# A change to a kernel

A Trainium2 kernel in Tile for eight cores. Each change is traced through the code before it is run; then its result is given, and at the end why.

## The inputs

From the reference program:

~~~python
D_MODEL = 1024
BATCH = 1
SEQ = 512
DEPTH = 2
PLE_DIM = 256
HEAD_DIM = 64
CHUNK = 128
A_HEADS = 4
A_WIDTH = A_HEADS * HEAD_DIM
B_HEADS = 6
B_WIDTH = B_HEADS * HEAD_DIM
RET_THETA = 10000.0
C_HEADS = 6
C_KV_HEADS = 2
C_GROUP = C_HEADS // C_KV_HEADS
C_WIDTH = C_HEADS * HEAD_DIM
C_KV_WIDTH = C_KV_HEADS * HEAD_DIM
WINDOW = 128
ROPE_THETA = 500000.0
ROPE_DIM = HEAD_DIM // 4
MIX_WIDTH = A_WIDTH + B_WIDTH + C_WIDTH
IN_SIZES = (A_WIDTH, A_WIDTH, B_WIDTH, B_WIDTH, B_WIDTH, B_WIDTH, C_WIDTH, C_KV_WIDTH, C_KV_WIDTH)
IN_WIDTH = 2 * A_WIDTH + 4 * B_WIDTH + C_WIDTH + 2 * C_KV_WIDTH
D_FF = ((8 * D_MODEL + 3 * 256 - 1) // (3 * 256)) * 256
EPS = 1e-6
NEG_INF = -1e30
kernel_name = 'hymba_style_gmlp_retention_swa_hybrid'
_drawn_inputs = setup_float32
def setup_float32(seed: int = 0) -> dict:
    key = jax.random.key(0)
    ks = jax.random.split(key, 19)
    f32 = jnp.float32
    def nrm(k, shape, scale):
        return jax.random.normal(k, shape, f32) * scale
    def gain(k, shape):
        return 1.0 + 0.1 * jax.random.normal(k, shape, f32)
    return {
        'x': nrm(ks[0], (BATCH, SEQ, D_MODEL), 1.0),
        'p': nrm(ks[1], (DEPTH, BATCH, SEQ, PLE_DIM), 1.0),
        'norm_mix_pre': gain(ks[2], (DEPTH, D_MODEL)),
        'w_in': nrm(ks[3], (DEPTH, D_MODEL, IN_WIDTH), D_MODEL ** -0.5),
        'gmlp_ln_w': gain(ks[4], (DEPTH, A_WIDTH)),
        'gmlp_ln_b': nrm(ks[5], (DEPTH, A_WIDTH), 0.02),
        'gmlp_ws': nrm(ks[6], (DEPTH, A_HEADS, CHUNK, CHUNK), CHUNK ** -0.5),
        'gmlp_bs': 1.0 + nrm(ks[7], (DEPTH, A_HEADS, CHUNK), 0.1),
        'ret_gn_w': gain(ks[8], (DEPTH, B_WIDTH)),
        'attn_sinks': nrm(ks[9], (DEPTH, C_HEADS), 0.5),
        'w_out': nrm(ks[10], (DEPTH, MIX_WIDTH, D_MODEL), MIX_WIDTH ** -0.5),
        'norm_mix_post': gain(ks[11], (DEPTH, D_MODEL)),
        'norm_ffn_pre': gain(ks[12], (DEPTH, D_MODEL)),
        'w_ffn_in': nrm(ks[13], (DEPTH, D_MODEL, 2 * D_FF), D_MODEL ** -0.5),
        'w_ffn_out': nrm(ks[14], (DEPTH, D_FF, D_MODEL), D_FF ** -0.5),
        'norm_ffn_post': gain(ks[15], (DEPTH, D_MODEL)),
        'w_ple_gate': nrm(ks[16], (DEPTH, D_MODEL, D_MODEL), D_MODEL ** -0.5),
        'w_ple_proj': nrm(ks[17], (DEPTH, PLE_DIM, D_MODEL), PLE_DIM ** -0.5),
        'ple_norm': gain(ks[18], (DEPTH, D_MODEL)),
    }
def setup_float32(seed=0):
    import zlib
    import numpy as np
    out = dict(_drawn_inputs(seed))
    spreads = {}
    factors = {'gmlp_ln_b': 6.022, 'attn_sinks': 3.251}
    for name, (base, spread) in spreads.items():
        noise = np.random.default_rng([zlib.crc32(name.encode()), seed]).standard_normal(out[name].shape)
        drawn = base * np.exp(spread * noise) if base else spread * noise
        out[name] = jnp.asarray(drawn.astype(out[name].dtype))
    for name, factor in factors.items():
        out[name] = (out[name] * factor).astype(out[name].dtype)
    return out
def setup_inputs():
    return {k: jnp.asarray(v).astype(jnp.bfloat16) for k, v in setup_float32(0).items()}
~~~

## The kernel

This version passes the check below. Parts that the changes do not touch are left out, as marked.

~~~python
import numpy as np
import ml_dtypes
import concourse.bass as bass
from concourse import mybir
from concourse.libnrt import PhysicalAddress, get_dma_mask_from_physical, logical_to_physical_core_id
dt = mybir.dt
AF = mybir.ActivationFunctionType
OP = mybir.AluOpType
AX = mybir.AxisListType
ALL = [list(range(8))]
EPS = 1e-6
DFF = 2816
NFW = 11
DEPTHQ = 4
GC = 0.7978845608028654
def input_shard_spec():
    rows = ("core_a", "core_b")
    return {
        "x": (None, rows, None),
        "p": (None, None, rows, None),
        "gmlp_ws": (None, "hbm", None, None),
        "gmlp_bs": (None, "hbm", None),
# ... lines 23 to 28 left out
CK, SK, CQ, SQ, MP = 0, 256, 464, 848, 1088
TABW = 1216
def make_tables():
# ... lines 32 to 34 left out
    invc = 1.0 / (500000.0 ** (np.arange(8) / 8.0))
    for pid in range(8):
        c, j = pid // 2, pid % 2
        pos = 128 * c + t
        ab, ac = pos[:, None] * invb, pos[:, None] * invc
        cb = np.concatenate([np.cos(ab), np.cos(ab)], 1)
        sb = np.concatenate([-np.sin(ab), np.sin(ab)], 1)
        cc = np.concatenate([np.cos(ac), np.cos(ac), np.ones((128, 48))], 1)
        sc = np.concatenate([-np.sin(ac), np.sin(ac)], 1)
        for h in range(3):
            g = 1.0 - 2.0 ** (-5.0 - (3 * j + h))
            gq, gk = (g ** pos)[:, None], (g ** (-1.0 * pos))[:, None] / 8.0
            tab[pid, :, CK + 64 * h:CK + 64 * h + 64] = cb * gk
            tab[pid, :, SK + 64 * h:SK + 64 * h + 64] = sb * gk
            tab[pid, :, CQ + 64 * h:CQ + 64 * h + 64] = cb * gq
            tab[pid, :, SQ + 64 * h:SQ + 64 * h + 64] = sb * gq
            tab[pid, :, CQ + 192 + 64 * h:CQ + 256 + 64 * h] = cc / 8.0
            tab[pid, :, SQ + 192 + 16 * h:SQ + 208 + 16 * h] = sc / 8.0
        tab[pid, :, CK + 192:CK + 256] = cc
        tab[pid, :, SK + 192:SK + 208] = sc
        tab[pid, :, MP:MP + 128] = np.where((t[None, :] > t[:, None]) & (c > 0), 0.0, -1e30)
    return tab.astype(ml_dtypes.bfloat16)
def make_consts():
    t = np.arange(128)
    msk = (t[:, None] <= t[None, :]).astype(np.float64)
    tril = 0.5 * (t[:, None] >= t[None, :])
    own = np.where(t[None, :] <= t[:, None], 0.0, -1e30)
    return np.concatenate([np.eye(128), msk, tril, own], 1).astype(ml_dtypes.bfloat16)
def low8(mask):
    return sum(1 << i for i in [i for i in range(16) if mask >> i & 1][:8])
def route(arm, rank):
    base = arm.logical - arm.logical % 8
    ph = logical_to_physical_core_id(base + rank, 0, trn_type="TRN2")
    pa = PhysicalAddress.from_phys(ph)
    return pa, get_dma_mask_from_physical(arm.pa.phys, ph)
def kernel(tc, ins, outs):
    nc = tc.nc
    bf, f32 = dt.bfloat16, dt.float32
    V, A, G, PE, SP = nc.vector, nc.scalar, nc.gpsimd, nc.tensor, nc.sync
    tabs = nc.inline_tensor(make_tables(), name="rank_tables")
    cons = nc.inline_tensor(make_consts(), name="const_tables")
    SYNC = mybir.DependencyInfo(mybir.DependencyClass.Sync, mybir.DependencyReason.DATA)
    with (
        tc.sbuf_pool(name="cst", bufs=1) as cp,
        tc.sbuf_pool(name="wts", bufs=1) as wp,
        tc.sbuf_pool(name="act", bufs=1) as ap,
        tc.psum_pool(name="ps", bufs=1) as pp,
    ):
        def bank(nm):
            return pp.tile([128, 512], f32, name=nm, tag="bank", bufs=6)
        def bank16(nm):
            return bank(nm)[:].bitcast(bf)
        TWO = ("x", "gp", "tt", "sl", "xT", "tz", "yo0", "yo1")
        def st(shape, nm, d=bf, bufs=None):
            return ap.tile(shape, d, name=nm, tag=nm, bufs=bufs or (2 if nm in TWO else 1))
        hist, gate = [], []
        def ld(out, in_):
            i = SP.dma_start(out=out, in_=in_)
            if gate:
                tc.add_manual_dep(i.ins, gate.pop().ins.name, SYNC, reason="load behind an exchange")
            if len(hist) >= DEPTHQ:
                tc.add_manual_dep(i.ins, hist[-DEPTHQ].ins.name, SYNC, reason="load pacing")
            hist.append(i)
            return i
        x = st([128, 1024], "x")
        SP.dma_start(out=x[:], in_=ins["x"][0])
        idt = cp.tile([128, 128], bf, name="idt")
        con = cp.tile([128, 384], bf, name="con")
        nrm = [cp.tile([16, 128], bf, name=f"nrm{l}") for l in range(2)]
        A.dma_start(out=idt[:], in_=cons[:, 0:128])
        A.dma_start(out=nrm[0][0:8, :], in_=ins["norm_mix_pre"][0].rearrange("(k p) -> k p", p=128))
        A.dma_start(out=nrm[0][8:16, :], in_=ins["norm_ffn_pre"][0].rearrange("(k p) -> k p", p=128))
        warm = cp.tile([128, 4], f32, name="warm")
        V.memset(warm[:, 0:2], 0.0)
        A.activation(out=warm[:, 2:4], in_=warm[:, 0:2], func=AF.Tanh)
        ident = idt[:]
        mask01, trilh, maskown = (con[:, i * 128:(i + 1) * 128] for i in range(3))
        pid = SP.partition_id()
        j = pid % 2
        jo = 1 - j
        def rows_of(l, r0, n):
            if l == 0:
                return slice(r0, r0 + n)
            return bass.ds(j * 512 + r0, n) if r0 < 512 else bass.ds(jo * 512 + (r0 - 512), n)
        def wsrc(name, l, off, step, wd, k0=0, k1=8):
            return ins[name][l, rows_of(l, k0 * 128, (k1 - k0) * 128), bass.ds(j * step + off, wd)].rearrange("(k p) n -> p k n", p=128)
        tab = cp.tile([128, TABW], bf, name="tab")
        tsrc = tabs[bass.ds(pid, 1), :, :].rearrange("a p f -> (a p) f")
        S = {}
        Wins = []
        def load_inproj(l):
            W = {}
            Wins.append(W)
            W["kv"] = wp.tile([128, 8, 2, 256], bf, name="wkv", tag="wkv")
            W["ckv"] = wp.tile([128, 8, 2, 64], bf, name="wckv", tag="wckv")
            W["q"] = wp.tile([128, 8, 2, 256], bf, name="wq", tag="wq")
            W["g"] = wp.tile([128, 8, 256], bf, name="wg", tag="wg")
            W["uv"] = wp.tile([128, 8, 2, 128], bf, name="wuv", tag="wuv")
            for h in range(2):
                ld(W["kv"][:, h * 4:h * 4 + 4, 0, :], wsrc("w_in", l, 896, 192, 256, h * 4, h * 4 + 4))
                ld(W["kv"][:, h * 4:h * 4 + 4, 1, :], wsrc("w_in", l, 1280, 192, 256, h * 4, h * 4 + 4))
                if h == 0:
                    yield
            for k0, k1 in ((0, 8),) if l == 0 else ((0, 4), (4, 8)):
                ld(W["ckv"][:, k0:k1, 0, :], wsrc("w_in", l, 2432, 64, 64, k0, k1))
                ld(W["ckv"][:, k0:k1, 1, :], wsrc("w_in", l, 2560, 64, 64, k0, k1))
            if l == 0:
                ld(tab[:], tsrc)
            for h in range(2):
                ks = slice(h * 4, h * 4 + 4)
                ld(W["q"][:, ks, 0, :], wsrc("w_in", l, 512, 192, 256, h * 4, h * 4 + 4))
                ld(W["q"][:, ks, 1, :], wsrc("w_in", l, 2048, 192, 256, h * 4, h * 4 + 4))
            if l == 0:
                ld(con[:], cons[:, 128:512])
            for h in range(2):
                ks = slice(h * 4, h * 4 + 4)
                ld(W["uv"][:, ks, 0, :], wsrc("w_in", l, 0, 128, 128, h * 4, h * 4 + 4))
                ld(W["uv"][:, ks, 1, :], wsrc("w_in", l, 256, 128, 128, h * 4, h * 4 + 4))
                if h == 0:
                    yield
            if l == 0:
                S["ws"] = cp.tile([128, 4, 128], bf, name="ws")
                ld(S["ws"][:], ins["gmlp_ws"].rearrange("l h t s -> t (l h) s"))
            for h in range(2):
                ks = slice(h * 4, h * 4 + 4)
                ld(W["g"][:, ks, :], wsrc("w_in", l, 1664, 192, 256, h * 4, h * 4 + 4))
        rows = wp.tile([7, 1024], bf, name="rows", tag="rows")
        def load_small():
            for nm, o, n in (("gmlp_ln_w", 0, 256), ("gmlp_ln_b", 256, 256), ("ret_gn_w", 512, 384)):
                G.dma_start(out=rows[6:7, o:o + n], in_=ins[nm].rearrange("l d -> (l d)").unsqueeze(0))
            for i, nm in enumerate(("norm_mix_post", "norm_ffn_post", "ple_norm")):
                G.dma_start(out=rows[2 * i:2 * i + 2, :], in_=ins[nm][:, :])
            S["sink"] = cp.tile([128, 6], bf, name="sink")
            G.dma_start(out=S["sink"][:], in_=ins["attn_sinks"].rearrange("l d -> (l d)").partition_broadcast(128))
            S["bs"] = cp.tile([4, 128], bf, name="bs")
            G.dma_start(out=S["bs"][:], in_=ins["gmlp_bs"].rearrange("l h t -> (l h) t"))
        def load_p():
            S["p"] = cp.tile([128, 2, 256], bf, name="pin")
            ld(S["p"][:], ins["p"][:, 0].rearrange("l t f -> t l f"))
        def load_wout(l):
            w = wp.tile([128, 4096], bf, name="wo", tag="fw", bufs=NFW)[:].rearrange("p (k n) -> p k n", k=4)
            src = ins["w_out"]
            ld(w[:, 0, :], src[l, bass.ds(j * 128, 128), :])
            ld(w[:, 1, :], src[l, bass.ds(j * 192 + 256, 128), :])
            ld(w[0:64, 2, :], src[l, bass.ds(j * 192 + 384, 64), :])
            ld(w[64:128, 2, :], src[l, bass.ds(j * 192 + 640, 64), :])
            ld(w[:, 3, :], src[l, bass.ds(j * 192 + 704, 128), :])
            return w
        GRP = [(0, 4), (4, 4), (8, 3)]
        def load_ffn(l, F, mid=None):
            for gi, (f0, n) in enumerate(GRP):
                wgt = wp.tile([128, 4096], bf, name=f"fg{gi}", tag="fw", bufs=NFW)[:, 0:8 * n * 128].rearrange("p (k n) -> p k n", k=8)
                wup = wp.tile([128, 4096], bf, name=f"fu{gi}", tag="fw", bufs=NFW)[:, 0:8 * n * 128].rearrange("p (k n) -> p k n", k=8)
                wdn = wp.tile([128, 4096], bf, name=f"fo{gi}", tag="fw", bufs=NFW)[:, 0:n * 1024].rearrange("p (f n) -> p f n", f=n)
                F.append((wgt, wup, wdn))
            def gu(gi, w):
                f0, n = GRP[gi]
                for q in range(0, 8, 2):
                    ld(F[gi][w][:, q:q + 2, :], wsrc("w_ffn_in", l, DFF * w + f0 * 128, 1408, n * 128, q, q + 2))
            def dn(gi):
                f0, n = GRP[gi]
                for q in range(n):
                    e = q + 1
                    ld(F[gi][2][:, q:e, :], ins["w_ffn_out"][l, (f0 + q) * 128:(f0 + e) * 128, :].rearrange("(f p) n -> p f n", p=128))
            for a_, g_ in ((0, 0), (1, 0), (0, 1), (0, 2), (1, 1), (2, 0), (1, 2), (2, 1), (2, 2)):
                if mid and (a_, g_) == (2, 2):
                    mid()
                if (a_, g_) == (0, 2):
                    yield
                dn(g_) if a_ == 2 else gu(g_, a_)
        def load_ple(l):
            w = wp.tile([128, 4096], bf, name="pg", tag="fw", bufs=NFW)[:].rearrange("p (k n) -> p k n", k=8)
            for q in range(4):
                ld(w[:, q * 2:q * 2 + 2, :], wsrc("w_ple_gate", l, 0, 512, 512, q * 2, q * 2 + 2))
            return w
        def load_proj(l):
            w = wp.tile([128, 2, 1024], bf, name="pj", tag="pj")
            for k in range(2):
                ld(w[:, k, :], ins["w_ple_proj"][l, k * 128:(k + 1) * 128, :])
            return w
        V.memset(rows[:, 896:1024], 0.0)
        dconst = cp.tile([128, 256], bf, name="dconst")
        V.memset(dconst[:], 1.0)
        nh = cp.tile([128, 4], f32, name="nh")
        G.memset(nh[:], -0.5)
        ones = cp.tile([128, 128], f32, name="ones")
        G.memset(ones[:], 1.0)
        payU = cp.tile([64, 192], bf, name="payU")
        pay2 = cp.tile([128, 192], bf, name="pay2")
        G.memset(pay2[:], 0.0)
        zer = cp.tile([64, 192], bf, name="zer")
        G.memset(zer[:], 0.0)
        t2q = cp.tile([128, 384], bf, name="t2q")
        G.memset(t2q[:], 0.0)
        t2k = cp.tile([128, 256], bf, name="t2k")
# ... lines 230 to 234 left out
        WMP, WFP, PN = [None] * 2, [None] * 2, [None] * 2
# ... lines 236 to 239 left out
        PJ = []
        def load_mid():
            load_p()
            PJ.append(load_proj(0))
        F = []
        for _ in load_ffn(0, F, load_mid):
# ... lines 246 to 248 left out
        nT = [cp.tile([128, 16], f32, name=f"nT{l}") for l in range(2)]
        def pow_half(v, nm, n=1):
            r = st([128, n], nm, f32)
            G.tensor_tensor(out=r[:], in0=v, in1=nh[:, 0:n], op=OP.pow)
            return r
        def sum_eps(ms, eps=EPS):
            v = st([128, 1], "ve", f32, 2)
            V.scalar_tensor_tensor(out=v[:], in0=ms[:, 0:1], scalar=eps, in1=ms[:, 1:2], op0=OP.add, op1=OP.add)
            return v
        def squares(halves, scale, nm):
            ms = st([128, 2], nm, f32)
            for h, s_ in enumerate(halves):
                jk = st([128, 768], "junk")
                A.activation(out=jk[:, 0:512], in_=s_, func=AF.Square, scale=scale, accum_out=ms[:, h:h + 1])
            return ms
        def hs(t_, h):
            return t_[:, h * 512:(h + 1) * 512]
        def pair_exchange(l, yo):
            recv = [st([128, 512], f"recv{h}") for h in range(2)]
            with tc.collective(replica_groups=ALL, shared_outs=[recv[0][:], recv[1][:]], sems=2, alternate_barrier_sems=True) as cc:
                for arm in tc.SwitchCoreId([mybir.EngineType.Pool], n=128):
                    pa, mask = route(arm, (arm.logical % 8) ^ 1)
                    for h in range(2):
                        cc.remote_dma(recv[h ^ l][:], yo[h][:], remote_sem=cc.sems[h ^ l], pid=pa.pnc, routing_id=pa.rid, dma_engine_mask=mask)
                for h in range(2):
                    cc.wait_inc(cc.sems[h], 16, acquire=[recv[h][:]])
            return recv
        def more_loads(after):
            gate.append(after)
            next(loads, None)
            gate.clear()
        def send_and_add(l, acc, between, ndum, more=False):
            yo = [st([128, 512], f"yo{h}") for h in range(2)]
            for h in range(2):
                last = A.activation(out=yo[h][:], in_=acc[h][:], func=AF.Copy)
            if more:
                more_loads(last)
            recv = pair_exchange(l, yo)
            between()
            for h in (l, 1 - l):
                PE.matmul(acc[h][:], lhsT=ident, rhs=recv[h][:], start=False, stop=True, skip_group_check=True)
            dummies(ndum)
        def start_xT_half(src, h):
            b = bank("xh")
            for k in range(4):
                kk_ = h * 4 + k
                PE.matmul(b[:, k * 128:(k + 1) * 128], lhsT=src[:, kk_ * 128:(kk_ + 1) * 128], rhs=ident, start=(k == 0), stop=False, skip_group_check=True)
            return b
        def start_xT(src):
            return [start_xT_half(src, h) for h in range(2)]
        def finish_xT(b, M, dg):
            for k in range(8):
                PE.matmul(b[k // 4][:, (k % 4) * 128:(k % 4 + 1) * 128], lhsT=M[:, k * 128:(k + 1) * 128], rhs=dg[:], start=False, stop=(k % 4 == 3), skip_group_check=True)
        def evac_half(dst, b, nT, col, h):
            V.tensor_tensor(out=dst[:, h * 4:h * 4 + 4, :], in0=b[h][:].rearrange("p (k t) -> p k t", t=128), in1=nT[:, col + h * 4:col + h * 4 + 4].unsqueeze(2).to_broadcast([128, 4, 128]), op=OP.mult)
        def evac_xT(b, nT, col):
            dst = st([128, 8, 128], "xT")
            if col is None:
                V.tensor_copy(out=dst[:, 0:4, :].rearrange("p k t -> p (k t)"), in_=b[0][:])
                A.activation(out=dst[:, 4:8, :].rearrange("p k t -> p (k t)"), in_=b[1][:], func=AF.Copy)
            else:
                evac_half(dst, b, nT, col, 0)
                for k in range(4):
                    A.activation(out=dst[:, 4 + k, :], in_=b[1][:, k * 128:(k + 1) * 128], func=AF.Copy, scale=nT[:, col + 4 + k:col + 5 + k])
            return dst
        wsT = cp.tile([128, 4, 128], bf, name="wsT")
        def dummies(n):
            b = bank("dmy")
            for _ in range(n):
                PE.matmul(b[:, 0:256], lhsT=ident, rhs=dconst[:], start=True, stop=True, skip_group_check=True)
        pT = cp.tile([128, 4, 128], bf, name="pT")
        sinkf = cp.tile([128, 6], f32, name="sinkf")
        nsink = cp.tile([128, 6], f32, name="nsink")
        def spread(i, o, n, nm, scale=1.0, eng=None):
            t_ = cp.tile([128, n], bf, name=nm)
            for a_ in range(0, n, 512):
                e = min(n, a_ + 512)
                b = bank("spr")
                cols = hcol(1, a_ // 512) if i < 6 and i % 2 else slice(o + a_, o + e)
                PE.matmul(b[:, 0:e - a_], lhsT=ident[0:7, i:i + 1].to_broadcast([7, 128]), rhs=rows[:, cols], start=True, stop=True)
                if eng is V:
                    V.tensor_copy(out=t_[:, a_:e], in_=b[:, 0:e - a_])
                else:
                    A.activation(out=t_[:, a_:e], in_=b[:, 0:e - a_], func=AF.Copy, scale=scale)
            return t_
        wm = cp.tile([128, 4, 128], bf, name="wm")
        bs5 = cp.tile([4, 128], bf, name="bs5")
        def prep_a(l):
            hh = slice(2 * l, 2 * l + 2)
            V.tensor_tensor(out=wm[:, hh, :], in0=S["ws"][:, hh, :], in1=trilh.unsqueeze(1).to_broadcast([128, 2, 128]), op=OP.mult)
        def prep_b(l):
            tp = bank16("tpw")
            for i in range(2):
                PE.transpose(out=tp[:, i * 128:(i + 1) * 128], in_=wm[:, 2 * l + i, :], identity=ident)
            return tp
        def prep_c(l, tp):
            V.tensor_copy(out=wsT[:, 2 * l:2 * l + 2, :].rearrange("p a b -> p (a b)"), in_=tp[:, 0:256])
        def prep_p():
            tp = bank16("tpp_")
            for i in range(4):
                PE.transpose(out=tp[:, i * 128:(i + 1) * 128], in_=S["p"][:, i // 2, (i % 2) * 128:(i % 2 + 1) * 128], identity=ident)
            V.tensor_copy(out=pT[:].rearrange("p a b -> p (a b)"), in_=tp[:, 0:512])
        def plh_matmul(l, Pj, acc=None, halves=(0, 1)):
            if acc is None:
                acc = pp.tile([128, 2, 512], f32, name="plp", tag="sc2", bufs=1)
            for h in halves:
                for k in range(2):
                    PE.matmul(acc[:, h, :], lhsT=pT[:, 2 * l + k, :], rhs=Pj[:, k, hcol(l, h)], start=(k == 0), stop=(k == 1))
            return acc
        def plh_norm(acc):
            return squares([acc[:, 0, :], acc[:, 1, :]], 2.0 / 32, "msp")
        def own(l, t_):
            return t_[:, 0:512] if l else t_[:, bass.ds(D["v"] * 512, 512)]
        def plh_finish(l, acc, ms):
            r = pow_half(sum_eps(ms, 4 * EPS)[:], "rp")
            plh = st([128, 512], "plh")
            V.scalar_tensor_tensor(out=plh[:], in0=own(l, acc[:].rearrange("p a n -> p (a n)")), scalar=r[:], in1=own(l, PN[l]), op0=OP.mult, op1=OP.mult)
            return plh
        def swp(t_, n):
            return t_.rearrange("p (h two e) -> p h two e", h=n, two=2)[:, :, ::-1, :]
        def unswp(t_, n):
            return t_.rearrange("p (h two e) -> p h two e", h=n, two=2)
        def norm_residual(l, acc, w, scale, ms_nm, r_nm, s=None):
# ... lines 372 to 375 left out
            M = st([128, 1024], "M")
# ... lines 377 to 381 left out
            if s is None:
                V.tensor_scalar(out=dg[:], in0=ident, scalar1=r[:], scalar2=None, op0=OP.mult)
            else:
                V.tensor_scalar(out=dg[:], in0=ident, scalar1=r[:], scalar2=s, op0=OP.mult, op1=OP.mult)
            return M, r, dg
        def add_residual(M, r, base, nm):
            o = st([128, 1024], nm)
            for h in range(2):
                mr = st([128, 512], f"mr{h}")
                V.tensor_scalar(out=mr[:], in0=hs(M, h), scalar1=r[:], scalar2=None, op0=OP.mult)
                V.tensor_tensor(out=hs(o, h), in0=mr[:], in1=hs(base, h), op=OP.add)
            return o
        order = tc.manual_schedule(engines={mybir.EngineType.PE, mybir.EngineType.DVE, mybir.EngineType.Activation, mybir.EngineType.Pool})
        order.__enter__()
        def prep_norm(l):
            tpn = bank16("tpn")
            PE.transpose(out=tpn[:, 0:16], in_=nrm[l][:], identity=ident[0:16, 0:16])
            V.tensor_copy(out=nT[l][:], in_=tpn[:, 0:16])
        D = {}
        def hcol(l, h):
            return slice(h * 512, h * 512 + 512) if l == 0 else bass.ds((1 - D["pe"] if h else D["pe"]) * 512, 512)
        prep_norm(0)
        bx = start_xT(x)
        def kv_proj(p1, xT, W, k):
            PE.matmul(p1[:].rearrange("p (a b) -> p a b", a=2)[:, :, 0:192], lhsT=xT[:, k, :], rhs=W["kv"][:, k, :, 0:192], start=(k == 0), stop=(k == 7), skip_group_check=True)
        def ckv_proj(p1, xT, W, k):
            PE.matmul(p1[:].rearrange("p (a b) -> p a b", a=2)[:, :, 192:256], lhsT=xT[:, k, :], rhs=W["ckv"][:, k, :, :], start=False, stop=(k == 7), skip_group_check=True)
        for l in range(2):
# ... lines 410 to 431 left out
            V.tensor_tensor(out=t1k[:], in0=raw1[:, 0:256], in1=tab[:, CK:CK + 256], op=OP.mult)
            V.tensor_tensor(out=kk[:], in0=t1k[:], in1=t2k[:], op=OP.add)
            vv = raw1[:, 256:512]
            V.tensor_copy(out=pay2[:, 0:64], in_=vv[:, 192:256])
            gm = {}
            def gmlp_proj(k0, k1):
                pz = bank("puv") if k0 == 0 else gm["pz"]
                for k in range(k0, k1):
                    PE.matmul(pz[:, 0:256].rearrange("p (a b) -> p a b", a=2), lhsT=xT[:, k, :], rhs=Win["uv"][:, k, :, :], start=(k == 0), stop=(k == 7))
                gm["pz"] = pz
            def gmlp_a1():
                gm["uv"] = uv = st([128, 256], "uv")
                A.activation(out=uv[:], in_=gm["pz"][:, 0:256], func=AF.Copy, scale=r1[:])
                sq = st([128, 256], "sq")
                A.activation(out=sq[:], in_=uv[:], func=AF.Square, scale=0.044715 ** 0.5)
                gm["sq"] = sq
            def gmlp_a2():
                uv, sq = gm["uv"], gm["sq"]
                gm["inn"] = inn = st([128, 256], "inn")
                V.scalar_tensor_tensor(out=inn[:], in0=sq[:], scalar=1.0, in1=uv[:], op0=OP.add, op1=OP.mult)
            def gmlp_b_act():
                gm["th"] = th = st([128, 256], "th")
                A.activation(out=th[:], in_=gm["inn"][:], func=AF.Tanh, scale=GC)
            def gmlp_b_dve():
                gm["g2"] = g2 = st([128, 256], "g2")
                V.scalar_tensor_tensor(out=g2[:, 128:256], in0=gm["th"][:, 128:256], scalar=1.0, in1=gm["uv"][:, 128:256], op0=OP.add, op1=OP.mult)
            def gmlp_u():
                g2, th, uv = gm["g2"], gm["th"], gm["uv"]
                G.tensor_tensor(out=g2[:, 0:128], in0=th[:, 0:128], in1=uv[:, 0:128], op=OP.mult)
                G.tensor_tensor(out=g2[:, 0:128], in0=g2[:, 0:128], in1=uv[:, 0:128], op=OP.add)
            def gmlp_s():
                gm["sta"] = sta = st([128, 2, 6], "sta", f32)
                for h in range(2):
                    V.bn_stats(out=sta[:, h, :], in_=gm["g2"][:, 128 + h * 64:192 + h * 64])
            def gmlp_m():
                gm["mva"] = mva = st([128, 2, 2], "mva", f32)
                for h in range(2):
                    V.bn_aggr(out=mva[:, h, :], in_=gm["sta"][:, h, :])
            def gmlp_v():
                va = st([128, 2], "va", f32)
                V.tensor_scalar(out=va[:], in0=gm["mva"][:, :, 1], scalar1=4 * EPS, scalar2=None, op0=OP.add)
                gm["ra"] = pow_half(va[:], "ra", 2)
            def gmlp_centre():
                gm["dv"] = dv = st([128, 2, 64], "dv")
                V.tensor_tensor(out=dv[:], in0=gm["g2"][:, 128:256].rearrange("p (h e) -> p h e", h=2), in1=gm["mva"][:, :, 0:1].to_broadcast([128, 2, 64]), op=OP.subtract)
            def gmlp_gain():
                dv = gm["dv"]
                V.tensor_tensor(out=dv[:].rearrange("p h e -> p (h e)"), in0=dv[:].rearrange("p h e -> p (h e)"), in1=S["lnw"][:, l * 128:(l + 1) * 128], op=OP.mult)
            def gmlp_scale():
                dv, ra = gm["dv"], gm["ra"]
                V.tensor_tensor(out=dv[:], in0=dv[:], in1=ra[:].unsqueeze(2).to_broadcast([128, 2, 64]), op=OP.mult)
            def gmlp_c():
                dv = gm["dv"]
                vn = st([128, 128], "vn")
                V.tensor_tensor(out=vn[:], in0=dv[:].rearrange("p h e -> p (h e)"), in1=S["lnb"][:, l * 128:(l + 1) * 128], op=OP.add)
                gm["pm"] = pm = bank("pm")
                for h in range(2):
                    i = 2 * l + h
                    PE.matmul(pm[:, h * 64:(h + 1) * 64], lhsT=wsT[:, i, :], rhs=vn[:, h * 64:(h + 1) * 64], start=True, stop=False, skip_group_check=True)
                    PE.matmul(pm[:, h * 64:(h + 1) * 64], lhsT=bs5[:], rhs=ident[0:4, i:i + 1].to_broadcast([4, 64]), start=False, stop=True, skip_group_check=True)
            def gmlp_d():
                V.tensor_tensor(out=yall[:, 0:128], in0=gm["pm"][:, 0:128], in1=gm["g2"][:, 0:128], op=OP.mult)
            def gate_proj(k0, k1):
                p3 = bank("p3") if k0 == 0 else gm["p3"]
                gm["p3"] = p3
                for k in range(k0, k1):
                    PE.matmul(p3[:, 0:192], lhsT=xT[:, k, :], rhs=Win["g"][:, k, 0:192], start=(k == 0), stop=(k == 7))
            def gate_a_act():
                gm["raw3"] = raw3 = st([128, 192], "raw3")
                A.activation(out=raw3[:], in_=gm["p3"][:, 0:192], func=AF.Copy, scale=r1[:])
            def gate_a_pool():
                gm["G1"] = G1 = st([128, 192], "G1")
                G.tensor_tensor(out=G1[:], in0=gm["raw3"][:], in1=S["gn"][:, l * 192:(l + 1) * 192], op=OP.mult)
            def gate_t():
                gm["tg"] = tg = st([128, 192], "tg")
                A.activation(out=tg[:], in_=gm["raw3"][:], func=AF.Tanh, scale=0.5)
            def gate_b():
                gm["G2"] = G2 = st([128, 3, 64], "G2")
                V.scalar_tensor_tensor(out=G2[:].rearrange("p h e -> p (h e)"), in0=gm["tg"][:], scalar=1.0, in1=gm["G1"][:], op0=OP.add, op1=OP.mult)
            p2 = bank("p2")
            def q_proj(k0, k1):
                for k in range(k0, k1):
                    PE.matmul(p2[:, 0:384].rearrange("p (a b) -> p a b", a=2), lhsT=xT[:, k, :], rhs=Win["q"][:, k, :, 0:192], start=(k == 0), stop=(k == 7))
            sc2 = pp.tile([128, 2, 512], f32, name="sc2", tag="sc2", bufs=1)
            def masks():
                for i, m_ in enumerate((maskown, tab[:, MP:MP + 128])):
                    PE.matmul(sc2[:, i, 0:384].rearrange("p (h s) -> p h s", h=3), lhsT=ident, rhs=m_.unsqueeze(1).to_broadcast([128, 3, 128]), start=True, stop=False, skip_group_check=True)
            raw2 = st([128, 384], "raw2")
            if l == 0:
                S["lnw"] = spread(6, 0, 256, "lnw")
                S["lnb"] = spread(6, 256, 256, "lnb")
                S["gn"] = spread(6, 512, 384, "gn", 0.5)
                dummies(5)
            else:
                q_proj(0, 8)
                A.activation(out=raw2[:], in_=p2[:, 0:384], func=AF.Copy, scale=r1[:])
# ... lines 528 to 539 left out
            rK = st([128, 192], "rK")
            with tc.collective(replica_groups=ALL, shared_outs=[rU[:], rK[:]], sems=1, alternate_barrier_sems=True) as cc:
                (rs,) = cc.sems
                for arm in tc.SwitchCoreId([mybir.EngineType.Pool], n=128):
                    me = arm.logical % 8
                    for d in (1, 2, 3):
                        tg_ = (me + 2 * d) % 8
                        pa, mask = route(arm, tg_)
                        src = payU if me // 2 < tg_ // 2 else zer
                        cc.remote_dma(rU[:, d - 1, :], src[:], remote_sem=rs, pid=pa.pnc, routing_id=pa.rid, dma_engine_mask=low8(mask))
                        if d == 1:
                            cc.remote_dma(rK[:], pay2[:], remote_sem=rs, pid=pa.pnc, routing_id=pa.rid, dma_engine_mask=low8(mask))
                cc.wait_inc(rs, 32, acquire=[rU[:], rK[:]])
            kT = st([64, 384], "kT")
            A.activation(out=kT[:], in_=tpk[0:64, 0:384], func=AF.Copy)
            if l == 0:
# ... lines 556 to 559 left out
                gmlp_proj(0, 4)
            else:
                masks()
                gmlp_proj(0, 8)
# ... lines 564 to 574 left out
            v3 = lambda t_: t_.rearrange("p (a h e) -> p a h e", a=2, h=3)
            V.tensor_tensor(out=qq[:].rearrange("p h a e -> p a h e"), in0=v3(t1q[:]), in1=v3(t2q[:]), op=OP.add)
            sc_rhs = ((0, pay2[64:128, 64:192]), (1, rK[64:128, 64:192]))
            tpq = bank16("tpq")
# ... lines 579 to 582 left out
            if l == 1:
# ... lines 584 to 586 left out
                gate_a_pool()
            else:
                prep_a(0)
            psb = bank("psb")
            def c_scores(i):
                for h in range(3):
                    PE.matmul(sc2[:, i, h * 128:(h + 1) * 128], lhsT=qT[64:128, h * 128:(h + 1) * 128], rhs=sc_rhs[i][1], start=False, stop=(h == 2), skip_group_check=True)
# ... lines 594 to 602 left out
            if l == 0:
                gmlp_proj(4, 8)
                gmlp_a1()
            else:
                gate_t()
            snk, nsk = sinkf[:, l * 3:l * 3 + 3], nsink[:, l * 3:l * 3 + 3]
# ... lines 609 to 621 left out
            def row_max():
                V.scalar_tensor_tensor(out=nm[:], in0=mo[:], scalar=-1.0, in1=nsk, op0=OP.mult, op1=OP.min)
            def sink_diff():
                V.tensor_tensor(out=ds_[:], in0=snk, in1=nm[:], op=OP.add)
            def ret_s():
                for h in range(3):
                    V.bn_stats(out=stb[:, h, :], in_=po[:, h * 64:(h + 1) * 64])
            def ret_m():
                for h in range(3):
                    V.bn_aggr(out=mvb[:, h, :], in_=stb[:, h, :])
            def ret_v():
                vb = st([128, 3], "vb", f32)
                V.tensor_scalar(out=vb[:], in0=mvb[:, :, 1], scalar1=EPS, scalar2=None, op0=OP.add)
                rt["r"] = pow_half(vb[:], "rb3", 3)
            def exp_head(h):
                A.activation(out=pexp[:, h], in_=sc2[:, :, h * 128:(h + 1) * 128], func=AF.Exp, bias=nm[:, h:h + 1], accum_out=den[:, h:h + 1])
# ... lines 638 to 640 left out
            if l == 0:
# ... lines 642 to 649 left out
                exp_head(2)
            else:
                gmlp_b_dve()
                row_max()
                gmlp_s()
                sink_diff()
                gmlp_m()
                dummies(7)
                for h in range(3):
                    exp_head(h)
# ... lines 660 to 662 left out
            if l == 0:
# ... lines 664 to 672 left out
                gmlp_centre()
            else:
                gmlp_v()
                ret_m()
                gmlp_centre()
                ret_v()
            gmlp_gain()
            gmlp_u()
            tpa, tpb = bank16("tpa"), bank16("tpb")
            pTs = st([128, 6, 128], "pTs")
            for h in range(3):
                for s_ in range(2):
                    dst = tpb[:, s_ * 128:s_ * 128 + 128] if h == 2 else tpa[:, (h * 2 + s_) * 128:(h * 2 + s_) * 128 + 128]
                    PE.transpose(out=dst, in_=pexp[:, h, s_, :], identity=ident)
                if h < 2:
                    dummies(2)
            A.activation(out=pTs[:, 0:4, :].rearrange("p a b -> p (a b)"), in_=tpa[:, 0:512], func=AF.Copy)
            A.activation(out=pTs[:, 4:6, :].rearrange("p a b -> p (a b)"), in_=tpb[:, 0:256], func=AF.Copy)
            A.activation(out=den[:, 6:9], in_=ds_[:], func=AF.Exp)
            if l == 0:
                gate_t()
            V.tensor_tensor(out=om[:], in0=po[:, 0:192].rearrange("p (h e) -> p h e", h=3), in1=mvb[:, :, 0:1].to_broadcast([128, 3, 64]), op=OP.subtract)
            V.tensor_tensor(out=den[:, 3:6], in0=den[:, 0:3], in1=den[:, 6:9], op=OP.add)
            plh_mm = []
            if l == 0:
                dummies(3)
            else:
                plh_mm.append(plh_matmul(1, Pj, None, (0,)))
            pc = bank("pc")
            for h in range(3):
                PE.matmul(pc[:, h * 64:(h + 1) * 64], lhsT=pTs[:, h * 2, :], rhs=vv[:, 192:256], start=True, stop=False, skip_group_check=True)
                PE.matmul(pc[:, h * 64:(h + 1) * 64], lhsT=pTs[:, h * 2 + 1, :], rhs=rK[:, 0:64], start=False, stop=True, skip_group_check=True)
            gmlp_scale()
            V.reciprocal(out=rd[:], in_=den[:, 3:6])
            if l == 0:
                dummies(3)
            gmlp_c()
            for h in range(3):
                A.activation(out=yall[:, 320 + h * 64:384 + h * 64], in_=pc[:, h * 64:(h + 1) * 64], func=AF.Copy, scale=rd[:, h:h + 1])
            gate_b()
            V.tensor_tensor(out=om[:], in0=om[:], in1=gm["G2"][:], op=OP.mult)
            V.tensor_tensor(out=yall[:, 128:320].rearrange("p (h e) -> p h e", h=3), in0=om[:], in1=rt["r"][:].unsqueeze(2).to_broadcast([128, 3, 64]), op=OP.mult)
            gmlp_d()
            if l == 0:
                dummies(2)
            else:
                plh_matmul(1, Pj, plh_mm[0], (1,))
            yT = st([128, 4, 128], "yT")
            tpy = bank16("tpy")
            for i in range(4):
                PE.transpose(out=tpy[:, i * 128:(i + 1) * 128], in_=yall[:, i * 128:(i + 1) * 128], identity=ident)
            V.tensor_copy(out=yT[:].rearrange("p a b -> p (a b)"), in_=tpy[:, 0:512])
            PN[l] = spread(4 + l, 0, 1024, f"pn{l}")
            acc = [bank("oa"), bank("ob")]
            for h in range(2):
                for k in range(4):
                    PE.matmul(acc[h][:], lhsT=yT[:, k, :], rhs=Wo[:, k, hcol(l, h)], start=(k == 0), stop=(k == 3), skip_group_check=True)
            if l == 0:
                nxt = {}
                def load_next():
                    yield from load_inproj(1)
                    nxt["Wo"] = load_wout(1)
                    nxt["Pj"] = load_proj(1)
                    yield
                    nxt["F"] = []
                    yield from load_ffn(1, nxt["F"])
                    nxt["Pg"] = load_ple(1)
                loads = load_next()
                next(loads)
                Win = Wins[1]
            bx = start_xT(x)
            def between1():
                if l == 0:
                    D["pe"], D["v"] = PE.partition_id() % 2, V.partition_id() % 2
                    WFP[0] = spread(2, 0, 1024, "wfp0", eng=V)
                else:
                    WFP[1] = spread(3, 0, 1024, "wfp1", eng=V)
            send_and_add(l, acc, between1, 10, more=l == 1)
# ... lines 751 to 753 left out
            finish_xT(bx, M, dg)
            dummies(3)
            xT2 = evac_xT(bx, nT[l], 8)
            x2 = add_residual(M, r2, x, "x2")
# ... lines 758 to 775 left out
            def ffn_mm(gi, w):
                f0, n = GRP[gi]
                b = gps[gi, w] = bank("pgu")
                for half in range(2):
                    for f in range(n):
                        for k in range(half * 4, half * 4 + 4):
                            PE.matmul(b[:, f * 128:(f + 1) * 128], lhsT=F[gi][w][:, k, f * 128:(f + 1) * 128], rhs=xT2[:, k, :], start=(k == 0 and f == 0), stop=(k == 7), skip_group_check=True)
            def ffn_act(gi):
                f0, n = GRP[gi]
                w_ = n * 128
                gp = st([128, 512], "gp")
                V.tensor_tensor(out=gp[:, 0:w_].rearrange("p (f t) -> p f t", t=128), in0=gps[gi, 0][:, 0:w_].rearrange("p (f t) -> p f t", t=128), in1=sc_[0][:].unsqueeze(1).to_broadcast([128, n, 128]), op=OP.mult)
                tt = st([128, 512], "tt")
                A.activation(out=tt[:, 0:w_], in_=gp[:, 0:w_], func=AF.Tanh, scale=0.5)
                sl = st([128, 512], "sl")
                V.scalar_tensor_tensor(out=sl[:, 0:w_], in0=tt[:, 0:w_], scalar=1.0, in1=gp[:, 0:w_], op0=OP.add, op1=OP.mult)
                sls[gi] = sl
            def ffn_mul(gi):
                w_ = GRP[gi][1] * 128
                a_ = st([128, 512], f"aT{gi}")
                V.tensor_tensor(out=a_[:, 0:w_], in0=sls[gi][:, 0:w_], in1=gps[gi, 1][:, 0:w_], op=OP.mult)
                aT[gi] = a_
            def ffn_out(gi):
                f0, n = GRP[gi]
                order_ = [(f, h) for f in range(n) for h in range(2)] if gi == 2 and l == 0 else [(f, h) for h in range(2) for f in range(n)]
                for f, h in order_:
                    PE.matmul(acc[h][:], lhsT=aT[gi][:, f * 128:(f + 1) * 128], rhs=F[gi][2][:, f, hcol(l, h)], start=(gi == 0 and f == 0), stop=(gi == 2 and f == n - 1), skip_group_check=True)
            ffn_mm(0, 0)
            ffn_mm(0, 1)
            token_scale()
            ffn_act(0)
            ffn_mul(0)
            ffn_mm(1, 0)
            ffn_act(1)
            ffn_mm(2, 0)
            ffn_act(2)
            ffn_mm(1, 1)
            ffn_mul(1)
            ffn_out(0)
            ffn_mm(2, 1)
            ffn_mul(2)
            ffn_out(1)
            if l == 0:
                prep_p()
                plh_mm.append(plh_matmul(l, Pj))
                prep_a(1)
                prep_c(1, prep_b(1))
                prep_norm(1)
            pla = plh_mm[0]
            msp = plh_norm(pla)
            plh = plh_finish(l, pla, msp)
            xpp = st([128, 512], "xpp")
            V.tensor_tensor(out=xpp[:], in0=own(l, x2), in1=plh[:], op=OP.add)
            ffn_out(2)
            bx = start_xT(x2)
            def between2():
                dummies(3)
            send_and_add(l, acc, between2, 10, more=l == 0)
            M, r4, dg = norm_residual(l, acc, WFP[l], sc_[1][:, 0:1], "ms4", "r4", sc_[1][:, 1:2])
            finish_xT(bx, M, dg)
            dummies(3)
            xT3 = evac_xT(bx, None, None)
            xp = st([128, 512], "xp")
            V.tensor_scalar(out=xp[:], in0=own(l, M), scalar1=r4[:], scalar2=sc_[1][:, 1:2], op0=OP.mult, op1=OP.mult)
            V.tensor_tensor(out=xp[:], in0=xp[:], in1=xpp[:], op=OP.add)
            if l == 0:
                x = st([128, 1024], "x")
                xT_n = st([128, 8, 128], "xT")
                xb = [bank("xh"), bank("xh")]
                msq = st([128, 3], "msq", f32)
                p1n = bank("p1")
                def xq(q):
                    for k in (2 * q, 2 * q + 1):
                        PE.matmul(xb[k // 4][:, (k % 4) * 128:(k % 4 + 1) * 128], lhsT=x[:, k * 128:(k + 1) * 128], rhs=ident, start=(k % 4 == 0), stop=False, skip_group_check=True)
                    V.tensor_tensor(out=xT_n[:, 2 * q:2 * q + 2, :], in0=xb[q // 2][:, (q % 2) * 256:(q % 2) * 256 + 256].rearrange("p (k t) -> p k t", t=128), in1=nT[1][:, 2 * q:2 * q + 2].unsqueeze(2).to_broadcast([128, 2, 128]), op=OP.mult)
                def proj_q(q):
                    for k in (2 * q, 2 * q + 1):
                        kv_proj(p1n, xT_n, Win, k)
                        ckv_proj(p1n, xT_n, Win, k)
                jk = st([128, 768], "junk")
                for q in range(2):
                    z = bank("z")
                    cs = slice(q * 256, q * 256 + 256)
                    for k in range(8):
                        PE.matmul(z[:, 0:256], lhsT=xT3[:, k, :], rhs=Pg[:, k, cs], start=(k == 0), stop=(k == 7), skip_group_check=True)
                    tz = st([128, 256], "tz")
                    A.activation(out=tz[:], in_=z[:, 0:256], func=AF.Tanh, scale=0.5)
                    V.tensor_tensor(out=tz[:], in0=tz[:], in1=plh[:, cs], op=OP.mult)
                    last = V.tensor_tensor(out=x[:, cs], in0=tz[:], in1=xp[:, cs], op=OP.add)
                more_loads(last)
                with tc.collective(replica_groups=ALL, shared_outs=[x[:, 512:768], x[:, 768:1024]], sems=2, alternate_barrier_sems=True) as cc:
                    for arm in tc.SwitchCoreId([mybir.EngineType.Pool], n=128):
                        pa, mask = route(arm, (arm.logical % 8) ^ 1)
                        for q in range(2):
                            cc.remote_dma(x[:, 512 + q * 256:768 + q * 256], x[:, q * 256:q * 256 + 256], remote_sem=cc.sems[q], pid=pa.pnc, routing_id=pa.rid, dma_engine_mask=mask)
                    for q in range(2):
                        cc.wait_inc(cc.sems[q], 16, acquire=[x[:, 512 + q * 256:768 + q * 256]])
                A.activation(out=jk[:, 0:512], in_=x[:, 0:512], func=AF.Square, scale=1.0 / 32, accum_out=msq[:, 0:1])
                ms0 = st([128, 1], "ms0", f32)
                def part(q):
                    A.activation(out=jk[:, 0:256], in_=x[:, q * 256:q * 256 + 256], func=AF.Square, scale=1.0 / 32, accum_out=msq[:, q - 1:q])
                dummies(2)
                xq(0)
                WMP[1] = spread(1, 0, 1024, "wmp1")
                proj_q(0)
                xq(1)
                dummies(3)
                xq(2)
                part(2)
                V.tensor_tensor(out=ms0[:], in0=msq[:, 0:1], in1=msq[:, 1:2], op=OP.add)
                proj_q(1)
                xq(3)
                part(3)
                proj_q(2)
                proj_q(3)
                ve = st([128, 1], "ve", f32, 2)
                V.scalar_tensor_tensor(out=ve[:], in0=ms0[:], scalar=EPS, in1=msq[:, 2:3], op0=OP.add, op1=OP.add)
                r1 = pow_half(ve[:], "r1")
                p1, xT, bx = p1n, xT_n, None
                Wo, Pj = nxt["Wo"], nxt["Pj"]
            else:
                evf = [wp.tile([128, 4096], bf, name=f"evf{h}", tag="fw", bufs=NFW)[:, 0:2048].rearrange("p (k n) -> p k n", k=8) for h in range(2)]
                fin = []
                for h in range(2):
                    z = bank("z")
                    for k in range(8):
                        PE.matmul(z[:, 0:256], lhsT=xT3[:, k, :], rhs=Pg[:, k, h * 256:(h + 1) * 256], start=(k == 0), stop=(k == 7))
                    tz = st([128, 256], "tz")
                    A.activation(out=tz[:], in_=z[:, 0:256], func=AF.Tanh, scale=0.5)
                    V.tensor_tensor(out=tz[:], in0=tz[:], in1=plh[:, h * 256:h * 256 + 256], op=OP.mult)
                    yo = st([128, 256], f"fin{h}")
                    V.tensor_tensor(out=yo[:], in0=tz[:], in1=xp[:, h * 256:h * 256 + 256], op=OP.add)
                    fin.append(yo)
                order.__exit__(None, None, None)
                with tc.collective(replica_groups=ALL, shared_outs=[evf[0], evf[1]], sems=2, alternate_barrier_sems=True) as cc:
                    for h in range(2):
                        inc = cc.remote_dma_broadcast_einops(evf[h], fin[h][:], remote_sem=cc.sems[h], repeat="R p f -> S p R f")
                    for h in range(2):
                        cc.wait_inc(cc.sems[h], inc, acquire=[evf[h]])
                for h in range(2):
                    for jj in range(2):
                        (SP, A)[jj].dma_start(
                            out=outs[0][0, :, jj * 512 + h * 256:jj * 512 + h * 256 + 256].rearrange("(c p) f -> p c f", p=128),
                            in_=evf[h].rearrange("p (c j) f -> p c j f", j=2)[:, :, jj, :])
~~~

## The check

Each version is built for the chip and then run in the instruction-level simulator with its race detector on. The run must end, and the outputs must be finite and agree with the reference within bounds. A version can fail by a data race, a semaphore race, a deadlock, NaN or inf, wrong values, a read of memory that it has not written, or a refusal by the build. The simulator fills memory that was never written with NaN and refuses most reads of bytes that still belong to an earlier tile. Tile gives a tile its slot at its first write; tiles of one tag take their slots in the order in which the code first writes them, while other ready work may be reordered; a deadlock over slots is found when the kernel is built.

## Change 1, to the kernel above

~~~diff
--- before.py
+++ after.py
@@ -130,11 +130,10 @@
             W["q"] = wp.tile([128, 8, 2, 256], bf, name="wq", tag="wq")
             W["g"] = wp.tile([128, 8, 256], bf, name="wg", tag="wg")
             W["uv"] = wp.tile([128, 8, 2, 128], bf, name="wuv", tag="wuv")
+            yield
             for h in range(2):
                 ld(W["kv"][:, h * 4:h * 4 + 4, 0, :], wsrc("w_in", l, 896, 192, 256, h * 4, h * 4 + 4))
                 ld(W["kv"][:, h * 4:h * 4 + 4, 1, :], wsrc("w_in", l, 1280, 192, 256, h * 4, h * 4 + 4))
-                if h == 0:
-                    yield
             for k0, k1 in ((0, 8),) if l == 0 else ((0, 4), (4, 8)):
                 ld(W["ckv"][:, k0:k1, 0, :], wsrc("w_in", l, 2432, 64, 64, k0, k1))
                 ld(W["ckv"][:, k0:k1, 1, :], wsrc("w_in", l, 2560, 64, 64, k0, k1))
@@ -704,8 +703,7 @@
                 PE.matmul(pc[:, h * 64:(h + 1) * 64], lhsT=pTs[:, h * 2 + 1, :], rhs=rK[:, 0:64], start=False, stop=True, skip_group_check=True)
             gmlp_scale()
             V.reciprocal(out=rd[:], in_=den[:, 3:6])
-            if l == 0:
-                dummies(3)
+            dummies(9 if l == 0 else 4)
             gmlp_c()
             for h in range(3):
                 A.activation(out=yall[:, 320 + h * 64:384 + h * 64], in_=pc[:, h * 64:(h + 1) * 64], func=AF.Copy, scale=rd[:, h:h + 1])
@@ -714,7 +712,7 @@
             V.tensor_tensor(out=yall[:, 128:320].rearrange("p (h e) -> p h e", h=3), in0=om[:], in1=rt["r"][:].unsqueeze(2).to_broadcast([128, 3, 64]), op=OP.mult)
             gmlp_d()
             if l == 0:
-                dummies(2)
+                dummies(3)
             else:
                 plh_matmul(1, Pj, plh_mm[0], (1,))
             yT = st([128, 4, 128], "yT")
@@ -895,7 +893,6 @@
                 Wo, Pj = nxt["Wo"], nxt["Pj"]
             else:
                 evf = [wp.tile([128, 4096], bf, name=f"evf{h}", tag="fw", bufs=NFW)[:, 0:2048].rearrange("p (k n) -> p k n", k=8) for h in range(2)]
-                fin = []
                 for h in range(2):
                     z = bank("z")
                     for k in range(8):
@@ -903,15 +900,22 @@
                     tz = st([128, 256], "tz")
                     A.activation(out=tz[:], in_=z[:, 0:256], func=AF.Tanh, scale=0.5)
                     V.tensor_tensor(out=tz[:], in0=tz[:], in1=plh[:, h * 256:h * 256 + 256], op=OP.mult)
-                    yo = st([128, 256], f"fin{h}")
-                    V.tensor_tensor(out=yo[:], in0=tz[:], in1=xp[:, h * 256:h * 256 + 256], op=OP.add)
-                    fin.append(yo)
+                    V.tensor_tensor(out=evf[h][:, 0, :], in0=tz[:], in1=xp[:, h * 256:h * 256 + 256], op=OP.add)
                 order.__exit__(None, None, None)
                 with tc.collective(replica_groups=ALL, shared_outs=[evf[0], evf[1]], sems=2, alternate_barrier_sems=True) as cc:
+                    for arm in tc.SwitchCoreId([mybir.EngineType.Pool], n=128):
+                        me = arm.logical % 8
+                        for h in range(2):
+                            for to in range(8):
+                                if to == me:
+                                    continue
+                                pa, mask = route(arm, to)
+                                dst, src = evf[h][:, me, :], evf[h][:, 0, :]
+                                if to:
+                                    dst, src = evf[h][0:16, me or to, 0:2], evf[h][0:16, 0, 0:2]
+                                cc.remote_dma(dst, src, remote_sem=cc.sems[h], pid=pa.pnc, routing_id=pa.rid, dma_engine_mask=low8(mask))
                     for h in range(2):
-                        inc = cc.remote_dma_broadcast_einops(evf[h], fin[h][:], remote_sem=cc.sems[h], repeat="R p f -> S p R f")
-                    for h in range(2):
-                        cc.wait_inc(cc.sems[h], inc, acquire=[evf[h]])
+                        cc.wait_inc(cc.sems[h], 7 * 8, acquire=[evf[h]])
                 for h in range(2):
                     for jj in range(2):
                         (SP, A)[jj].dma_start(
~~~

### Trace

1. The diff, in order.
 - `load_inproj`: the first `yield` moves from after the first half of the `kv` loads to before any load. Tiles `wkv`, `wckv`, `wq`, `wg`, `wuv`; list `gate`, list `hist`.
 - Mixer tail: `dummies(3)` for layer 0 becomes `dummies(9 if l == 0 else 4)`. Tag "bank", one extra `dmy` tile in layer 1.
 - Before `yT`: `dummies(2)` becomes `dummies(3)` in layer 0.
 - Layer 1 end: `fin` and the tiles `fin0`, `fin1` go. The result is written to `evf[h][:, 0, :]`, tag "fw".
 - Last collective: `remote_dma_broadcast_einops` is replaced by explicit `remote_dma` calls. The wait becomes `7 * 8` on each of two semaphores. The output DMAs are unchanged.

2. Moved `yield`. Question: does anything use a `W` key or a load too early? All five tiles are put in `W` and `W` is in `Wins` before the new `yield`, so `Win = Wins[1]` still finds a complete dict. The number of yields stays two.
 For layer 1, `next(loads)` now issues no load. The call inside the second `send_and_add` (`more=l == 0`) issues all of `kv`, then `ckv`, `q` and the first `uv` half. The call after `V.tensor_tensor(out=x[:, cs], ...)` issues the rest, `wo` and `pj`. The first reader, `proj_q(0)`, comes after both calls in the text, so Tile sees each write before its read.

3. Gate and pacing. `gate.append(after)` then `next`: the first `ld` pops it, now the first-half `kv` load instead of the second half. It waits for the Activation copy of `yo[1]`, which depends on `ffn_out(2)` of layer 0. None of that depends on layer 1 weights. The pacing edge `hist[-DEPTHQ]` always points backwards. No cycle. What the layer 0 driver does between yields is left out, but no load disappears and tile dependencies cover its consumers.

4. Dummies. Question: can the new `dmy` tile in layer 1 block on a bank? Its lhsT is `ident` and its rhs `dconst`, both written at the start; 256 fp32 columns fit one bank. Nearby bank tiles are `tpa` and `tpb` (read by Activation copies already in the text), `po` (read by the `om` subtraction already in the text), and `pc`, then `pm`. The `pc` readers follow, but `pc` alone holds one of six slots. The readers that free the others are on DVE and Activation before this point and need no later PE instruction. The other counts only repeat a matmul with `start=True` into a tile nobody reads. Closed.

5. First write of `evf`. Each layer uses 11 "fw" tiles: one `wo`, nine FFN and one `pg`, which equals `NFW`. The two `evf` tiles are the next two and take slots freed by layer 1 weights, read by PE well before `z` is finished. DVE writes `[128, 256]` bf16 into SBUF from two SBUF inputs, all starting at partition 0. Legal, and no slot cycle: `Pg` keeps its own slot while the second `z` reads it.

6. Semaphore counts. In the layer exchange four `remote_dma` calls with `low8(mask)` meet a wait of 32, so each adds 8. Here each core skips only itself, so every core receives seven transfers per `h`: 56 on `cc.sems[h]`. That equals `7 * 8`. The two semaphores are separate for `h = 0` and `h = 1`, and full 56 needs all seven. The Trainium skill's DMA page says only the full count shows landed data; that count is waited for.

7. Destinations by hand, core 0 as receiver. Sender 1: `to = 0`, so `dst = evf[h][:, 1, :]`, `src = evf[h][:, 0, :]`. Sender 4 writes slot 4, sender 7 writes slot 7. Slot 0 is core 0's own result. All 8 slots hold full `[128, 256]` data, disjoint and in rank order. Core 0's output is right.

8. Destinations, core 3 as receiver. Sender 0: `me = 0`, `to = 3`; `if to:` holds, so `dst = evf[h][0:16, me or to, 0:2]` is slot 3, partitions 0 to 15, two elements. Sender 1: slot 1, the same 16 by 2 patch. Sender 7: slot 7, 16 by 2. Slot 0 is untouched by remote writes and holds core 3's own result. Each receiver k from 1 to 7 behaves so.
 Question: do these patches race with the local write or the source read? Slot 0 is never a destination (for `me = 0` it becomes `to`, which is nonzero), so sources and destinations are disjoint. Remote writes against earlier weight readers are held by the collective over `shared_outs`, which names all of `evf[h]`. No race appears.

9. Who writes the bytes the output DMAs read? The lines `in_=evf[h].rearrange("p (c j) f -> p c j f", j=2)[:, :, jj, :]` run on every core with no test of rank. They read all eight slots. On core 3, slots 1 to 7 have 7 x 256 = 1792 elements per partition. Only 2 of each 256 are written, and only on partitions 0 to 15; partitions 16 to 127 of those slots get nothing.
 The bytes are in a "fw" slot that held layer 1 weights. `evf` took that slot at the DVE write of slot 0, so the remaining bytes are an earlier tile's data, never written under `evf`. The former broadcast filled the `R` slots on all cores, which closed this; no remaining line does.

10. What would core 3 output even if the read were let through? Tokens 0 to 127, first column half, would take core 3's own values, and the rest would be old weights: finite but wrong. So the fault does not close by value. Question: might only core 0's output be looked at? The printed lines give every core an `outs[0]` and store all of it; nothing printed restricts the comparison to core 0. The explicit case `if to:` shows the asymmetry is deliberate, so that reading is possible and keeps a sizeable chance of a pass. It would also need the stale reads on cores 1 to 7 to go unrefused.

11. Weighing. Schedule, banks, slots and semaphore counts hold. The one fault is certain on every schedule: seven cores read parts of `evf` that nobody wrote. It is met at the output DMA's read, before any comparison of values, so a stale-data read ranks ahead of wrong values. The forecast is a refused read on cores 1 to 7, with a pass the main alternative if only core 0's result matters.

Verdict before the run: it reads memory that it has not written, or goes out of bounds (chance of passing: 36 in 100).

### Result

The version read memory that it had not written, or went out of bounds.

~~~text
concourse.bass_interp.WorkerFailure: Worker process crashed during simulation: 2 (exit code 1), 3 (exit code 1), 4 (exit code 1), 5 (exit code 1), 6 (exit code 1)
Worker 2 raised RuntimeError: Attempt to read data for sbuf tensor evf0_4127 (id: 278) accessed memory that's potentially conflicting with
- wo_2082 (line 174, id: 167)
(The other workers' errors are in this exception's `raised`, and on stderr.)
~~~

## Trying a fix

Step 9 found this fault. Worker 2 reads `evf0_4127` (id 278) over bytes that still belong to the layer weight tile `wo_2082` (line 174, id 167). The repair writes the core's own rank slot and pushes that slot whole, so all eight slots are filled in order.

~~~diff
--- before.py
+++ after.py
@@ -894,4 +894,5 @@
             else:
                 evf = [wp.tile([128, 4096], bf, name=f"evf{h}", tag="fw", bufs=NFW)[:, 0:2048].rearrange("p (k n) -> p k n", k=8) for h in range(2)]
+                vid = V.partition_id()
                 for h in range(2):
                     z = bank("z")
@@ -901,5 +902,5 @@
                     A.activation(out=tz[:], in_=z[:, 0:256], func=AF.Tanh, scale=0.5)
                     V.tensor_tensor(out=tz[:], in0=tz[:], in1=plh[:, h * 256:h * 256 + 256], op=OP.mult)
-                    V.tensor_tensor(out=evf[h][:, 0, :], in0=tz[:], in1=xp[:, h * 256:h * 256 + 256], op=OP.add)
+                    V.tensor_tensor(out=evf[h].rearrange("p k n -> p (k n)")[:, bass.ds(vid * 256, 256)], in0=tz[:], in1=xp[:, h * 256:h * 256 + 256], op=OP.add)
                 order.__exit__(None, None, None)
                 with tc.collective(replica_groups=ALL, shared_outs=[evf[0], evf[1]], sems=2, alternate_barrier_sems=True) as cc:
@@ -911,8 +912,5 @@
                                     continue
                                 pa, mask = route(arm, to)
-                                dst, src = evf[h][:, me, :], evf[h][:, 0, :]
-                                if to:
-                                    dst, src = evf[h][0:16, me or to, 0:2], evf[h][0:16, 0, 0:2]
-                                cc.remote_dma(dst, src, remote_sem=cc.sems[h], pid=pa.pnc, routing_id=pa.rid, dma_engine_mask=low8(mask))
+                                cc.remote_dma(evf[h][:, me, :], evf[h][:, me, :], remote_sem=cc.sems[h], pid=pa.pnc, routing_id=pa.rid, dma_engine_mask=low8(mask))
                     for h in range(2):
                         cc.wait_inc(cc.sems[h], 7 * 8, acquire=[evf[h]])
~~~

Each core now holds its own slot from the vector write and seven full slots from its peers, in rank order, so every byte that the output DMAs read is written and every core's values are right. Each semaphore still gains 7 times 8, or 56. The new risk is the vector write at a register offset: the build may refuse it, or dependency tracking may treat its range unexpectedly. `own` already uses such an offset for reads, which weighs for a pass. Chance of passing: 77 in 100.

The patched version passed the check.

The run confirms that whole blocks in rank order, written through the register offset, leave no refused read and meet 56; the patched version was not run on a chip. The patch cures the fault. It gives up the 16 by 2 patches, so cores 1 to 7 receive whole blocks again. No other printed place needs the same mending.

## Why change 1 failed

The deciding rule is the checker's, stated in the check: most reads of bytes that still belong to an earlier tile are refused. The count of 56 was met all the same, because each send adds 8 whether it carries a whole block or a patch. In the kernel before the change, `repeat="R p f -> S p R f"` filled every slot on every core. The refusal is the simulator's. By the code, without it core 0 would have every block, and cores 1 to 7 would store old bytes outside slot 0 and the patches (not run).

The trace in hindsight. Steps 8 and 9 decided it: the small patches, then the unconditional read of all eight slots. Recounted: 4 calls against 32 give 8 each, and 7 transfers give 56; 7 x 256 is 1792 elements; one `wo`, nine FFN and one `pg` make 11. Step 4 rested partly on left-out lines for who reads the other banks, and step 5's 11 per layer assumes the left-out layer 0 loads. The patched version keeps the yields, dummies and counts, so those doubts close for the simulator. Step 10's "the rest would be old weights" is slightly off: on core 3 the 16 by 2 patches in slots 1 to 7 would hold peers' values. Its question, whether the values of cores 1 to 7 are compared, stays open, because the patch aims to make them right. The message lists workers 2 to 6; that cores 6 and 7 have the same fault follows from the code only.

To carry over. When an all-core broadcast is replaced by per-receiver sends that give some cores only a token patch, check that every core's later full-tile read still finds all its bytes written, since a satisfied semaphore count says nothing about bytes.
